# A change to a kernel

A Trainium2 kernel in Tile. Each change is traced through the code before it is run; then its result is given, and at the end why.

## The inputs

From the reference program:

~~~python
D_MODEL = 1024
BATCH = 1
SEQ = 1024
DEPTH = 2
N_MIXERS = 2
N_MLA_LAYERS = (DEPTH + 1) // 2
N_GMLP_LAYERS = DEPTH // 2
MLA_HEADS = 8
QK_NOPE_DIM = 128
QK_ROPE_DIM = 64
V_HEAD_DIM = 128
Q_LORA_RANK = 384
KV_LORA_RANK = 256
ROPE_BASE = 10000.0
Q_BLOCK = 128
GMLP_CHUNK = 128
GMLP_HALF = 2 * D_MODEL
GMLP_GROUPS = 8
GMLP_GROUP_DIM = GMLP_HALF // GMLP_GROUPS
D_FF = 4 * D_MODEL
PLE_DIM = 256
NORM_EPS = 1e-6
MAX_POS_OFFSET = 4096
kernel_name = "hybrid_mla_chunked_gmlp_trunk"
_first_inputs = setup_inputs
_narrow_inputs = setup_inputs
~~~

The reference program's inputs, by name, type and shape:

~~~text
x: float32 [1, 1024, 1024]
p: float32 [2, 1, 1024, 256]
positions: int32 [1, 1024]
norm_mix: float32 [2, 1024]
norm_ffn: float32 [2, 1024]
norm_ple: float32 [2, 1024]
mla_w_down: float32 [1, 1024, 704]
mla_q_lora_g: float32 [1, 384]
mla_kv_lora_g: float32 [1, 256]
mla_w_uq: float32 [1, 384, 1536]
mla_w_ukv: float32 [1, 256, 2048]
mla_q_nope_g: float32 [1, 128]
mla_q_rope_g: float32 [1, 64]
mla_k_nope_g: float32 [1, 128]
mla_k_rope_g: float32 [1, 64]
mla_w_out: float32 [1, 1024, 1024]
gmlp_w_in: float32 [1, 1024, 4096]
gmlp_ln_g: float32 [1, 2048]
gmlp_ln_b: float32 [1, 2048]
gmlp_w_s: float32 [1, 8, 128, 128]
gmlp_b_s: float32 [1, 8, 128]
gmlp_w_out: float32 [1, 2048, 1024]
ffn_w_up: float32 [2, 1024, 4096]
ffn_w_down: float32 [2, 4096, 1024]
ple_w_gate: float32 [2, 1024, 1024]
ple_w_proj: float32 [2, 256, 1024]
~~~

## The kernel

This version passes the check below. Parts that the changes do not touch are left out, as marked.

~~~python
from contextlib import ExitStack
import concourse.bass as bass
import concourse.tile as tile
from concourse import mybir
from concourse.masks import make_identity
from concourse._compat import with_exitstack
F32 = mybir.dt.float32
F32R = mybir.dt.float32r
BF16 = mybir.dt.bfloat16
I32 = mybir.dt.int32
AF = mybir.ActivationFunctionType
ALU = mybir.AluOpType
AX = mybir.AxisListType
P = 128
T = 1024
D = 1024
KT = D // P
NB = T // P
H = 8
ND = 128
RD = 64
QL = 384
KL = 256
LAT = QL + KL + RD
FF = 4096
GH = 2048
EPS = 1e-6
SCALE = (ND + RD) ** -0.5
NEG = -1e30
QB, PB = 2, 2
LEAD = 304
LNEXP = "natural_log_exp_and_others"
HALF_PI = 1.5707963267948966
TWO_PI = 6.283185307179586
@with_exitstack
def trunk(ctx: ExitStack, tc: tile.TileContext, I, out):
    nc = tc.nc
    V, S, G, PE = nc.vector, nc.scalar, nc.gpsimd, nc.tensor
    const = ctx.enter_context(tc.tile_pool(name="const", bufs=1))
    pa = ctx.enter_context(tc.tile_pool(name="pa", bufs=2))
    ph = ctx.enter_context(tc.tile_pool(name="ph", bufs=8))
    pw = ctx.enter_context(tc.tile_pool(name="pw", bufs=8))
    pr = ctx.enter_context(tc.tile_pool(name="pr", bufs=3))
    pt = ctx.enter_context(tc.tile_pool(name="pt", bufs=4))
    pb = ctx.enter_context(tc.tile_pool(name="pb", bufs=1))
    ps = ctx.enter_context(tc.tile_pool(name="ps", bufs=2, space=bass.MemoryType.PSUM))
    pd = ctx.enter_context(tc.tile_pool(name="pd", bufs=1, space=bass.MemoryType.DRAM))
    def psg(name):
        return ps.tile([P, 1024], F32, tag="g", name=name, bufs=2)
    def pso(name):
        return ps.tile([P, 512], F32, tag="o", name=name, bufs=4)
    def tmp(name, shape=None, dt=F32):
        return pt.tile(shape or [P, 1024], dt, tag="t", name=name)
    def mm(o, l, r, start, stop):
        PE.matmul(o, l, r, start=start, stop=stop)
    def f32(ap):
        return ap.bitcast(F32)
    idf = const.tile([P, P], F32, name="idf")
    make_identity(nc, idf)
    onesr = const.tile([P, P], F32R, name="onesr")
    epst = const.tile([P, 1], F32, name="epst")
# ... lines 62 to 65 left out
    G.memset(const.tile([P, LEAD], F32, name="lead"), 0.0)
    NG = 3 * 2 * KT + 2
    gT = const.tile([P, NG], F32, name="gT")
    gqk = const.tile([P, 1], F32, name="gqk")
    def gains_in(pool, parts, name, eng):
        nr = sum(n for _, n in parts)
        raw = pool.tile([nr, P], F32, name=f"graw{name}")
        r0 = 0
        for src, n in parts:
            eng.dma_start(raw[r0:r0 + n], src)
            r0 += n
        return raw, nr
    def gains_turn(raw, nr, c0):
        gps = pso(f"gps{c0}")
        PE.transpose(gps[:, :nr], raw, idf[:nr, :nr])
        V.tensor_copy(gT[:, c0:c0 + nr], gps[:, :nr])
    gains_turn(*gains_in(const, [(I["norm_mix"].rearrange("l (k p) -> (l k) p", p=P), 16)], "a", nc.sync), 0)
    def gain(kind, layer):
        o = kind * 16 + layer * 8
        return [gT[:, o + k:o + k + 1] for k in range(KT)]
    cnt = [0]
    def split(hi, lo, src):
        S.copy(hi, src)
        V.tensor_tensor(lo, src, f32(hi), op=ALU.subtract)
    def load_block(w, k0, f0, nk=4, nf=256):
        cnt[0] += 1
        i = cnt[0]
        raw = pr.tile([P, nk, nf], F32, tag="raw", name=f"raw{i}")
        nc.sync.dma_start(raw, w[k0 * P:(k0 + nk) * P, f0:f0 + nf].rearrange("(k p) f -> p k f", p=P))
        hi = pw.tile([P, nk, nf], F32R, tag="w", name=f"wh{i}")
        lo = pw.tile([P, nk, nf], F32R, tag="w", name=f"wl{i}")
        split(hi, lo, raw)
        return hi, lo
    def load_packed(w, k0, f0, nk, nf):
        cnt[0] += 1
        i = cnt[0]
        raw = pr.tile([P, nk, nf], F32, tag="raw", name=f"raw{i}")
        nc.sync.dma_start(raw, w[k0 * P:(k0 + nk) * P, f0:f0 + nf].rearrange("(k p) f -> p k f", p=P))
        both = pw.tile([P, 2, nk, nf], F32R, tag="w", name=f"wb{i}")
        split(both[:, 0], both[:, 1], raw)
        return both[:, 0], both[:, 1]
    par = [0]
    CS = [slice(0, 512), slice(512, T)]
    def gemm(blocks, rhs, f, name, seq=False, only=None):
        if only is not None:
            acc = {only: pso(name)}
            units = [(acc[only], CS[only])]
            csets = [(only,)]
        else:
            par[0] ^= 1
            if par[0]:
                full = psg(name)
                acc = [full[:, CS[c]] for c in range(2)]
                units = [(full, slice(0, T))] if not seq else [(acc[c], CS[c]) for c in range(2)]
            else:
                acc = [pso(f"{name}_{c}") for c in range(2)]
                units = [(acc[c], CS[c]) for c in range(2)]
            csets = [(0,), (1,)] if seq else [(0, 1)]
        nk = len(rhs)
        w = [(hi[:, kk, f * P:(f + 1) * P], lo[:, kk, f * P:(f + 1) * P]) for hi, lo in blocks for kk in range(hi.shape[1])]
        for cset in csets:
            for k, (wh, wl) in enumerate(w):
                for c in cset:
                    mm(acc[c], wh, rhs[k][c][0], k == 0, False)
                for c in cset:
                    mm(acc[c], wh, rhs[k][c][1], False, False)
                for c in cset:
                    mm(acc[c], wl, rhs[k][c][0], False, k == nk - 1)
        return units
    def chunked(hi, lo, n):
        return [[(hi[:, k, CS[c]], lo[:, k, CS[c]]) for c in range(2)] for k in range(n)]
    class Norm:
        def __init__(self, name, gains):
            self.name, self.g = name, gains
            self.hn = [[None, None] for _ in range(KT)]
            self.n = [0, 0]
            self.acc = self.rb = self.r = None
            self.shl, self.st = {}, {}
        def add(self, k, c, hk):
            self.add_split(k, c, hk)
            self.add_square(k, c, hk)
        def add_split(self, k, c, hk):
            n = f"{self.name}_{k}{c}"
            hi = phn.tile([P, 512], F32R, tag="hn", name=f"{n}h")
            lo = phn.tile([P, 512], F32R, tag="hn", name=f"{n}l")
            S.activation(hi, hk, AF.Copy, scale=self.g[k])
            V.scalar_tensor_tensor(lo, hk, self.g[k], f32(hi), op0=ALU.mult, op1=ALU.subtract)
            self.hn[k][c] = (hi, lo)
        def add_square(self, k, c, hk):
            n = f"{self.name}_{k}{c}"
            if self.acc is None:
                self.acc = pb.tile([P, T], F32, tag="acc", name=f"{self.name}_acc")
            acc = self.acc[:, CS[c]]
            if self.n[c] == 0:
                S.activation(acc, hk, AF.Square)
            else:
                sq = tmp(f"{n}sq")[:, :512]
                S.activation(sq, hk, AF.Square)
                V.tensor_tensor(acc, sq, acc, op=ALU.add)
            self.n[c] += 1
        def halve(self, c):
            acc = self.acc[:, CS[c]]
            shl = tmp(f"{self.name}{c}_shl", [P, 2, 512], F32R)
            self.last = S.copy(shl[:, 0], acc)
            V.tensor_tensor(shl[:, 1], acc, f32(shl[:, 0]), op=ALU.subtract)
            self.shl[c] = shl
        def sums(self, c, st):
            if c not in self.shl:
                self.halve(c)
            shl = self.shl[c]
            mm(st, onesr, shl[:, 0], True, False)
            mm(st, onesr, shl[:, 1], False, True)
            self.st[c] = st
        def roots(self, *chunks):
            if self.rb is None:
                self.rb = pb.tile([P, T], F32, tag="rb", name=f"{self.name}_rb")
            with tc.issue_after(self.last.ins):
                table = S.preload_act_table_set(LNEXP)
            for c in chunks:
                rb, st = self.rb[:, CS[c]], self.st[c]
                with tc.issue_after(table.ins):
                    S.activation(rb, st, AF.Ln, bias=epst, scale=1.0 / D)
                vr = tmp(f"{self.name}{c}_vr", [P, 2, 512])
                v, rr = vr[:, 0], vr[:, 1]
                S.activation(v, st, AF.Identity, bias=epst, scale=1.0 / D)
                S.activation(rb, rb, AF.Exp, scale=-0.5)
                S.activation(rr, rb, AF.Square)
                V.scalar_tensor_tensor(v, v, -0.5, rr, op0=ALU.mult, op1=ALU.mult)
                V.scalar_tensor_tensor(rb, v, 1.5, rb, op0=ALU.add, op1=ALU.mult)
        def finish(self, c, st):
            self.sums(c, st)
            self.roots(c)
        def tokens(self, c, pp=None):
            if self.r is None:
                self.r = const.tile([P, NB], F32, tag="rtok", name=f"{self.name}_r")
            if pp is None:
                pp = pso(f"{self.name}_tok{c}")
            for b in range(4):
                PE.transpose(pp[:, b * P:(b + 1) * P], self.rb[:, (c * 4 + b) * P:(c * 4 + b + 1) * P], idf)
            V.tensor_copy(self.r[:, c * 4:c * 4 + 4], pp.rearrange("p (b q) -> p b q", q=P)[:, :, 0])
    halves = {}
    def ffn(i, h, nrm, nxt, late):
        up, down = I["ffn_w_up"][i], I["ffn_w_down"][i]
        for s in range(FF // 512):
            ah = pa.tile([P, 4, T], F32R, tag="a", name=f"f{i}_ah{s}")
            al = pa.tile([P, 4, T], F32R, tag="a", name=f"f{i}_al{s}")
            for g in range(2):
                f0 = s * 512 + g * 256
                bl = [load_block(up, k0, f0) for k0 in (0, 4)]
                for f in range(2):
                    units = gemm(bl, nrm.hn, f, f"f{i}u{s}{g}{f}")
                    if nrm.rb is None:
                        for c in range(2):
                            nrm.sums(c, pso(f"f{i}st{c}"))
                        nrm.roots(0, 1)
                    rb = nrm.rb
                    t = tmp(f"f{i}t{s}{g}{f}")
                    k = 2 * g + f
                    for u, c in units:
                        V.scalar_tensor_tensor(t[:, c], u, 0.0, rb[:, c], op0=ALU.max, op1=ALU.mult)
                        S.activation(t[:, c], t[:, c], AF.Square)
                        S.copy(ah[:, k, c], t[:, c])
                        V.tensor_tensor(al[:, k, c], t[:, c], f32(ah[:, k, c]), op=ALU.subtract)
            rhs = chunked(ah, al, 4)
            if s == 1:
                halves[i] = p_split(i)
            if s < FF // 512 - 1:
                down_slice(down, 4 * s, rhs, h, f"f{i}d{s}", None)
            else:
                down_sweeps(down, 4 * s, rhs, h, f"f{i}d{s}", nxt, late)
    def down_slice(w, k0, rhs, h, name, nxt, seq=False):
        for q in range(4):
            bl = [load_block(w, k0, q * 256)]
            for f in range(2):
                j = 2 * q + f
                for u, c in gemm(bl, rhs, f, f"{name}{j}", seq and j == 0):
                    V.tensor_tensor(h[j][:, c], u, h[j][:, c], op=ALU.add)
                if nxt is not None:
                    for c in range(2):
                        nxt.add(j, c, h[j][:, CS[c]])
    def down_sweeps(w, k0, rhs, h, name, nxt, late):
        for c in range(2):
            for j in range(KT):
                bl = [load_packed(w, k0, j * P, 4, P)]
                for u, cs in gemm(bl, rhs, 0, f"{name}{j}{c}", only=c):
                    V.tensor_tensor(h[j][:, cs], u, h[j][:, cs], op=ALU.add)
                nxt.add(j, c, h[j][:, CS[c]])
                if c == 1:
                    if j == 1:
                        nxt.halve(0)
                    if j == 3:
                        nxt.sums(0, pso(f"{name}st"))
                        nxt.roots(0)
                        late()
    def p_split(i):
        pth = pb.tile([P, 2, T], F32R, tag="pth", name=f"pth{i}")
        ptl = pb.tile([P, 2, T], F32R, tag="ptl", name=f"ptl{i}")
        for hf in range(2):
            raw = pr.tile([P, 4, 256], F32, tag="raw", name=f"praw{i}{hf}")
            nc.sync.dma_start(raw, I["p"][i, 0, hf * 512:(hf + 1) * 512, :].rearrange("(b p) f -> p b f", p=P))
            for k in range(2):
                pp = pso(f"pp{i}{hf}{k}")
                for b in range(4):
                    PE.transpose(pp[:, b * P:(b + 1) * P], raw[:, b, k * P:(k + 1) * P], idf)
                split(pth[:, k, CS[hf]], ptl[:, k, CS[hf]], pp)
        return pth, ptl
    def ple(i, h, nrm, nxt, pth, ptl):
        wg, wp = I["ple_w_gate"][i], I["ple_w_proj"][i]
        sig = [pa.tile([P, 4, T], F32, tag="a", name=f"sig{i}{j}") for j in range(2)]
        def gate(j, c):
            bl = [load_block(wg, 0, j * P, nk=8, nf=P)]
            for u, cs in gemm(bl, nrm.hn, 0, f"pg{i}{j}{c}", only=c):
                if j == 0 and c == 1:
                    nrm.finish(1, psg(f"pst{i}")[:, :512])
                sg = sig[j // 4][:, j % 4, cs]
                V.tensor_tensor(sg, u, nrm.rb[:, cs], op=ALU.mult)
                S.activation(sg, sg, AF.Sigmoid)
        wj = {}
        def proj(j, c):
            if c == 0:
                wj[j] = [load_packed(wp, 0, j * P, 2, P)]
            for u, cs in gemm(wj[j], rhs, 0, f"pj{i}{j}{c}", only=c):
                sg = sig[j // 4][:, j % 4, cs]
                V.tensor_tensor(sg, u, sg, op=ALU.mult)
                G.tensor_tensor(h[j][:, cs], sg, h[j][:, cs], op=ALU.add)
                if c == 0:
                    nxt.add_split(j, c, h[j][:, cs])
                nxt.add_square(j, c, h[j][:, cs])
        rhs = chunked(pth, ptl, 2)
        for j in range(KT):
            gate(j, 0)
        for j in range(KT):
            proj(j, 0)
            gate(j, 1)
            if j > 0:
                proj(j - 1, 1)
        proj(KT - 1, 1)
    def load_cols(w, f0, name, slots):
        nf = 256 if slots == "w" else 512
        if slots == "w":
            parts = [tuple(pw.tile([P, 4, 256], F32R, tag="w", name=f"{name}{x}{j}") for x in "hl") for j in range(2)]
            ks = [0, 4]
        elif slots == "a":
            dst = [pa.tile([P, 8, 512], F32R, tag="a", name=f"{name}{x}") for x in "hl"]
            parts = [(dst[0][:, 2 * j:2 * j + 2], dst[1][:, 2 * j:2 * j + 2]) for j in range(4)]
            ks = [0, 2, 4, 6]
        else:
            dst = [pb.tile([P, 4, 512], F32R, tag=f"pt{x}", name=f"{name}{x}") for x in "hl"]
            parts = [(dst[0][:, 2 * j:2 * j + 2], dst[1][:, 2 * j:2 * j + 2]) for j in range(2)]
            parts += [tuple(pw.tile([P, 2, 512], F32R, tag="w", name=f"{name}{x}{j}") for x in "hl") for j in range(2)]
            ks = [4, 6, 0, 2]
        for k0, (hi, lo) in zip(ks, parts):
            nk = hi.shape[1]
            raw = pr.tile([P, nk, nf], F32, tag="raw", name=f"{name}r{k0}")
            nc.sync.dma_start(raw, w[k0 * P:(k0 + nk) * P, f0:f0 + nf].rearrange("(k p) f -> p k f", p=P))
            split(hi, lo, raw)
            yield [(k0 + k, hi[:, k], lo[:, k]) for k in range(nk)]
    def gmlp(h, nrm, nxt):
        w_in, w_out = I["gmlp_w_in"][0], I["gmlp_w_out"][0]
        vpark = pd.tile([NB, P, GH], F32, name="vpark")
        vst = tmp("vst", [P, NB, 5, 6])
        def proj_mm(o, w, b):
            c, bs = b // 4, slice((b % 4) * P, (b % 4 + 1) * P)
            for x, (k, wh, wl) in enumerate(w):
                rh, rl = nrm.hn[k][c]
                mm(o, rh[:, bs], wh, x == 0, False)
                mm(o, rh[:, bs], wl, False, False)
                mm(o, rl[:, bs], wh, False, x == KT - 1)
        def spatial_weights():
            wr = pr.tile([P, 8, P], F32, tag="raw", name="wsraw")
            nc.sync.dma_start(wr, I["gmlp_w_s"][0].rearrange("g t s -> t g s"))
            G.affine_select(out=wr, in_=wr, compare_op=ALU.is_ge, fill=0.0, base=0,
                            pattern=[[0, 8], [-1, P]], channel_multiplier=1)
            wsh = pb.tile([P, 8, P], F32R, tag="acc", name="wsh")
            wsl = pb.tile([P, 8, P], F32R, tag="rb", name="wsl")
            for hf in range(2):
                pp = pso(f"wsp{hf}")
                for g in range(4):
# ... lines 344 to 350 left out
            bst = const.tile([P, 8], F32, name="bst")
# ... lines 352 to 355 left out
        def stats(cc, b, o):
            _, f0, nf = plan[cc]
            t = tmp(f"vg{cc}{b}")[:, :nf]
            last = S.activation(t, o, AF.Gelu_apprx_tanh, scale=nrm.r[:, b:b + 1])
            V.bn_stats(vst[:, b, cc], t)
            G.dma_start(vpark[b, :, f0:f0 + nf], t)
            return last
        for cc, (_, f0, nf) in enumerate(plan):
# ... lines 364 to 395 left out
        mv = const.tile([P, NB, 2], F32, name="mv")
# ... lines 397 to 399 left out
        for gp in range(4):
# ... lines 401 to 406 left out
            yh, yl = (pa.tile([P, 4, T], F32R, tag="a", name=f"y{x}{gp}") for x in "hl")
            vhl = tmp(f"vhl{gp}", [P, 2, 512], F32R)
            us, vr = {}, {}
            def prep(b):
                if b % 2 == 0:
                    vr[0] = pr.tile([P, 2, 512], F32, tag="raw", name=f"vr{gp}{b}")
                    nc.sync.dma_start(vr[0], vpark[b:b + 2, :, f0:f0 + 512].rearrange("b p f -> p b f"))
                v = vr[0][:, b % 2]
                V.tensor_scalar(v, v, mv[:, b, 0:1], rs[:, b:b + 1], op0=ALU.subtract, op1=ALU.mult)
                G.tensor_tensor(v, v, gb[:, 0], op=ALU.mult)
                G.tensor_tensor(v, v, gb[:, 1], op=ALU.add)
                split(vhl[:, 0], vhl[:, 1], v)
            def unit(b):
                o = pso(f"up{gp}{b}")
                proj_mm(o, w, b)
                if b % 2 == 0:
                    us[b] = us[b + 1] = tmp(f"u{gp}{b}", [P, 2, 512])
                S.activation(us[b][:, b % 2], o, AF.Gelu_apprx_tanh, scale=r[:, b:b + 1])
            def spatial(b):
# ... lines 426 to 433 left out
                for e in range(2):
                    g = 2 * gp + e
                    es = slice(e * 256, (e + 1) * 256)
                    V.scalar_tensor_tensor(u[:, es], o[:, es], bst[:, g:g + 1], u[:, es], op0=ALU.add, op1=ALU.mult)
            def turn_y(b):
                u = us.pop(b)[:, b % 2]
                pp = pso(f"yp{gp}{b}")
                for j in range(4):
                    PE.transpose(pp[:, j * P:(j + 1) * P], u[:, j * P:(j + 1) * P], idf)
                bs = slice(b * P, (b + 1) * P)
                split(yh[:, :, bs], yl[:, :, bs], pp.rearrange("p (j t) -> p j t", t=P))
            for b in range(NB + 2):
                if b >= 2:
# ... lines 447 to 453 left out
            down_slice(w_out, 4 * gp, chunked(yh, yl, 4), h, f"go{gp}", nxt if gp == 3 else None, seq=True)
    def ple_out(i, h, nrm):
        wg, wp = I["ple_w_gate"][i], I["ple_w_proj"][i]
        def weights(q):
            f0 = q * 256
            both = tmp(f"ewp{q}", [P, 2, 2, 256], F32R)
            raw = pr.tile([P, 2, 256], F32, tag="raw", name=f"ewpr{q}")
            nc.sync.dma_start(raw, wp[:, f0:f0 + 256].rearrange("(k p) f -> p k f", p=P))
            split(both[:, 0], both[:, 1], raw)
            pj = [(both[:, 0, k], both[:, 1, k]) for k in range(2)]
            if q % 2:
                t = pa.tile([P, 2, 8, 256], F32R, tag="a", name=f"ewg{q}")
                parts = [(t[:, 0, 4 * j:4 * j + 4], t[:, 1, 4 * j:4 * j + 4]) for j in range(2)]
            else:
                parts = [tuple(pw.tile([P, 4, 256], F32R, tag="w", name=f"ewg{q}{j}{x}") for x in "hl") for j in range(2)]
            gt = []
            for j, (hi, lo) in enumerate(parts):
                raw = pr.tile([P, 4, 256], F32, tag="raw", name=f"ewgr{q}{j}")
                nc.sync.dma_start(raw, wg[j * 512:(j + 1) * 512, f0:f0 + 256].rearrange("(k p) f -> p k f", p=P))
                split(hi, lo, raw)
                gt += [(hi[:, k], lo[:, k]) for k in range(4)]
            return pj, gt
        nw = weights(0)
        yield
        nrm.tokens(0)
        pth, ptl = halves[i]
        for q in range(4):
            pj, gt = nw
            for b in range(NB):
                if q < 3 and b == 4:
                    nw = weights(q + 1)
                bs = slice(b * P, (b + 1) * P)
                if b % 2:
                    o, o2 = pso(f"e{q}{b}"), pso(f"eh{q}{b}")
                    oh = o2[:, :256]
                else:
                    o = psg(f"e{q}{b}")
                    oh = o[:, 512:768]
                og, op = o[:, :256], o[:, 256:512]
                for k in range(2):
                    wh, wl = pj[k]
                    mm(op, pth[:, k, bs], wh, k == 0, False)
                    mm(op, pth[:, k, bs], wl, False, False)
                    mm(op, ptl[:, k, bs], wh, False, k == 1)
                for f in range(2):
                    PE.transpose(oh[:, f * P:(f + 1) * P], h[2 * q + f][:, bs], idf)
                hs = slice((b % 4) * P, (b % 4 + 1) * P)
                for k in range(KT):
                    rh, rl = nrm.hn[k][b // 4]
                    wh, wl = gt[k]
                    mm(og, rh[:, hs], wh, k == 0, False)
                    mm(og, rh[:, hs], wl, False, False)
                    mm(og, rl[:, hs], wh, False, k == KT - 1)
                if q == 0 and b == 2:
                    nrm.finish(1, pso("est1"))
                    nrm.tokens(1)
                t = tmp(f"et{q}{b}")[:, :256]
                S.activation(t, og, AF.Sigmoid, scale=nrm.r[:, b:b + 1])
                V.tensor_tensor(t, op, t, op=ALU.mult)
                V.tensor_tensor(t, oh, t, op=ALU.add)
                nc.sync.dma_start(out[0, bs, q * 256:(q + 1) * 256], t)
    def mla(h, park):
        w_down, w_uq, w_ukv, w_out = (I[n][0] for n in ("mla_w_down", "mla_w_uq", "mla_w_ukv", "mla_w_out"))
        with tc.tile_pool(name="pm", bufs=1) as pm:
            g0 = gain(0, 0)
            idr = pm.tile([P, P], F32R, name="idr")
            V.tensor_copy(idr, idf)
            idb = pm.tile([P, P], BF16, name="idb")
# ... lines 522 to 526 left out
            maskb = pm.tile([P, P], BF16, name="maskb")
            V.tensor_copy(maskb, maskf[:, :P])
            def small_loads():
                pi = pm.tile([NB, P], I32, name="posi")
                G.dma_start(pi, I["positions"].rearrange("o (b p) -> (o b) p", p=P))
                gq = pm.tile([P, 2, RD], F32, name="gq")
                G.dma_start(gq[:, 0], I["mla_q_rope_g"].broadcast_to([P, RD]))
                G.dma_start(gq[:, 1], I["mla_k_rope_g"].broadcast_to([P, RD]))
                inv = pm.tile([P, 32], F32, name="inv")
# ... lines 536 to 542 left out
            def load_x(b):
                xraw[b] = pr.tile([P, D], F32, tag="raw", name=f"x{b}")
                nc.sync.dma_start(xraw[b], I["x"][0, b * P:(b + 1) * P, :])
            gb, pi, gq, inv = small_loads()
            load_x(0)
            wraw = [pa.tile([P, 4, LAT], F32, tag="a", name=f"wdraw{j}") for j in range(2)]
# ... lines 549 to 553 left out
            def down_weight(k):
                if k < 4:
                    hi = ph.tile([P, LAT], F32R, tag="h", name=f"wdh{k}")
                    lo = ph.tile([P, LAT], F32R, tag="h", name=f"wdl{k}")
                elif k < 6:
                    hi = pm.tile([P, LAT], F32R, tag="pt", name=f"wdh{k}", bufs=4)
                    lo = pm.tile([P, LAT], F32R, tag="pt", name=f"wdl{k}", bufs=4)
                elif k < 7:
                    hi = pw.tile([P, LAT], F32R, tag="w", name=f"wdh{k}")
                    lo = pw.tile([P, LAT], F32R, tag="w", name=f"wdl{k}")
                else:
                    both = pm.tile([P, 2, LAT], F32R, tag="kt", name="wdk7")
# ... lines 566 to 574 left out
            glat = pb.tile([P, QL + KL], F32, tag="rb", name="glat")
# ... lines 576 to 578 left out
            c4 = [pa.tile([P, 4, T], F32R, tag="a", name=f"c4{x}") for x in "hl"]
            c1 = pb.tile([P, 2, T], F32R, tag="pth", name="c1")
            ct = [(c4[0][:, k], c4[1][:, k]) for k in range(4)] + [(c1[:, 0], c1[:, 1])]
            kr = pb.tile([P, NB, RD], F32, tag="acc", name="kr")
# ... lines 583 to 585 left out
            def block_x(b):
# ... lines 587 to 591 left out
                xh = pm.tile([P, KT, P], F32R, tag="q", name=f"xh{b}", bufs=QB)
                xl = pm.tile([P, KT, P], F32R, tag="p", name=f"xl{b}", bufs=PB)
# ... lines 594 to 605 left out
            def square_x(b, x, xh, xl):
                bs = slice(b * P, (b + 1) * P)
                ss0 = const.tile([P, 1], F32, tag="ss0", name=f"ss0{b}", bufs=3)
                xs = tmp(f"xs{b}")
                S.activation(xs, x, AF.Square, scale=1.0 / 32.0, accum_out=ss0)
                G.tensor_tensor(xs, f32(xh).rearrange("p k t -> p (k t)"), f32(xl).rearrange("p k t -> p (k t)"), op=ALU.add)
                G.dma_start(park[:, :, bs].rearrange("k p t -> p k t"), xs.rearrange("p (k t) -> p k t", t=P))
                ss0s[b] = ss0
            def block_lat(b):
                xh, xl = xhl.pop(b)
                lp = psg(f"lat{b}")
                A, B = lp[:, :QL], lp[:, 512:512 + KL + RD]
# ... lines 618 to 633 left out
                ss = const.tile([P, 4], F32, tag="ssl", name=f"ssl{b}", bufs=2)
# ... lines 635 to 637 left out
                v0 = const.tile([P, 1], F32, tag="v0", name=f"v0{b}", bufs=2)
# ... lines 639 to 645 left out
            def block_c(b):
                bs = slice(b * P, (b + 1) * P)
                lat = lats.pop(b)
                cp, cq = pso(f"cp{b}"), pso(f"cq{b}")
                for k in range(4):
                    PE.transpose(cp[:, k * P:(k + 1) * P], lat[:, k * P:(k + 1) * P], idf)
                PE.transpose(cq[:, :P], lat[:, 4 * P:5 * P], idf)
                cpv = cp.rearrange("p (k t) -> p k t", t=P)
                S.copy(c4[0][:, :, bs], cpv)
                V.tensor_tensor(c4[1][:, :, bs], cpv, f32(c4[0][:, :, bs]), op=ALU.subtract)
                S.copy(c1[:, 0, bs], cq[:, :P])
                V.tensor_tensor(c1[:, 1, bs], cq[:, :P], f32(c1[:, 0, bs]), op=ALU.subtract)
            def drain(*gens):
                live = list(gens)
                n = 0
                while live:
                    for j, g in list(enumerate(gens)):
                        if g in live and n >= 3 * j and next(g, True):
                            live.remove(g)
                    n += 1
            krt = pb.tile([P, T], F32R, tag="rb", name="krt")
            def rotary_key(hf):
                hb = slice(hf * 4, hf * 4 + 4)
                kd = tmp(f"kd{hf}")
# ... lines 670 to 678 left out
                return khl
            def turn_key(hf, khl):
                kp = pso(f"krp{hf}").bitcast(F32R)
                for b in range(4):
                    PE.transpose(kp[:, b * P:(b + 1) * P], khl[:, b].rearrange("p a d -> p (a d)"), idr)
                S.copy(krt[:, CS[hf]], f32(kp))
            kT, vt, qt, prob, O, proj, pts = ({} for _ in range(7))
            qb = pm.tile([P, NB, ND + RD], F32, tag="qb", name="qb")
            wq, wkv = {}, {}
            def head_split(hi, lo, raw):
                G.tensor_scalar(hi, raw, 1.0, 1.0, op0=ALU.mult, op1=ALU.mult)
                G.tensor_tensor(lo, raw, f32(hi), op=ALU.subtract)
            def q_weights(hp, part):
                n = 384
                nk = 2 - part
                raw = pr.tile([P, nk, n], F32, tag="raw", name=f"qw{hp}{part}")
                nc.sync.dma_start(raw, w_uq[part * 256:part * 256 + nk * P, hp * n:(hp + 1) * n].rearrange("(k p) f -> p k f", p=P))
                if part == 0:
                    hi, lo = (pw.tile([P, 2, n], F32R, tag="w", name=f"qw{x}{hp}") for x in "hl")
# ... lines 698 to 700 left out
                else:
                    both = pw.tile([P, 2, n], F32R, tag="w", name=f"qw2{hp}")
                    head_split(both[:, 0], both[:, 1], raw[:, 0])
                    wq[hp].append((both[:, 0], both[:, 1]))
            def kv_weights(hd):
                raw = pr.tile([P, 2, 256], F32, tag="raw", name=f"kvw{hd}")
                nc.sync.dma_start(raw, w_ukv[:, hd * 256:(hd + 1) * 256].rearrange("(k p) f -> p k f", p=P))
                both = pw.tile([P, 2, 2, 256], F32R, tag="w", name=f"kvb{hd}")
                head_split(both[:, 0], both[:, 1], raw)
                wkv[hd] = [(both[:, 0, k], both[:, 1, k]) for k in range(2)]
            def product(o, bs, w, k0):
                for k, (wh, wl) in enumerate(w):
                    ch, cl = ct[k0 + k]
                    mm(o, ch[:, bs], wh, k == 0, False)
                    mm(o, ch[:, bs], wl, False, False)
                    mm(o, cl[:, bs], wh, False, k == len(w) - 1)
            def project(hd, p):
                if p == 0:
                    kT[hd] = pm.tile([P, 2, T], F32R, tag="kt", name=f"kT{hd}")
# ... lines 720 to 730 left out
                vv = pm.tile([P, 2, 256], F32R, tag="v", name=f"v{u}", bufs=8)
# ... lines 732 to 746 left out
                ss = const.tile([P, 6], F32, tag="ssq", name=f"ssq{u}", bufs=3)
# ... lines 748 to 758 left out
                def gmul(o, a, b):
                    G.tensor_tensor(o, a, b, op=ALU.mult)
# ... lines 761 to 766 left out
            tab = pb.tile([P, 4, NB, RD], F32, tag="ptl", name="tab")
            def rotary():
                with tc.issue_after(rope_tables(tab, pos, gq, inv).ins):
                    table.append(S.preload_act_table_set(LNEXP))
                gains_turn(*gb, 16)
                V.scalar_tensor_tensor(gqk, gT[:, 48:49], SCALE, gT[:, 49:50], op0=ALU.mult, op1=ALU.mult)
# ... lines 773 to 775 left out
            pf = pm.tile([NB, P], F32, name="posf")
# ... lines 777 to 779 left out
            pos = const.tile([P, NB], F32, name="pos")
# ... lines 781 to 800 left out
            def turn(hd, p):
# ... lines 802 to 814 left out
                q = pm.tile([P, 2, 2, 256], F32R, tag="q", name=f"q{u}", bufs=QB)
# ... lines 816 to 819 left out
            def prob_tile(name):
                np_[0] += 1
                if np_[0] % 3 == 0:
                    return pb.tile([P, T], F32, tag="acc", name=name)
                return pm.tile([P, T], F32, tag="p", name=name, bufs=PB)
            def scores(hd, p, rows):
                q = qt[hd, p]
                kh, kl = kT[hd][:, 0], kT[hd][:, 1]
                for i in rows:
# ... lines 829 to 846 left out
                    sm = const.tile([P, 4], F32, tag="sm", name=f"sm{u}", bufs=4)
# ... lines 848 to 854 left out
            def turn_p(hd, p, groups):
                pp = [prob[hd, 2 * p + i] for i in range(2)]
                res = pts.setdefault((hd, p), [])
                for g in groups:
# ... lines 859 to 869 left out
                    pt_ = pm.tile([P, 2, 512], F32R, tag="pt", name=f"pt{hd}{p}{g}", bufs=4)
# ... lines 871 to 873 left out
            def values(hd, p):
# ... lines 875 to 890 left out
                if p == 0:
                    O[hd] = ph.tile([P, T], F32, tag="h", name=f"O{hd}")
# ... lines 893 to 896 left out
            for x in range(1, nu + 3):
# ... lines 898 to 919 left out
                if x == nu:
                    oh, ol = (pa.tile([P, 4, T], F32R, tag="a", name=f"o4{x}") for x in "hl")
# ... lines 922 to 925 left out
                    for k in range(KT):
                        t = ph.tile([P, T], F32, tag="h", name=f"h{k}")
# ... lines 928 to 933 left out
    def rope_tables(tab, pos, gq, inv):
        MAGIC = 12582912.0
# ... lines 936 to 940 left out
        V.tensor_tensor(a, pos.unsqueeze(2).broadcast_to([P, NB, 32]), inv.unsqueeze(1).broadcast_to([P, NB, 32]), op=ALU.mult)
        V.tensor_scalar(b, a, 1.0 / TWO_PI, MAGIC, op0=ALU.mult, op1=ALU.add)
        V.tensor_scalar(b, b, MAGIC, None, op0=ALU.subtract)
        for cst in (c1, c2, c3):
            V.scalar_tensor_tensor(a, b, -cst, a, op0=ALU.mult, op1=ALU.add)
        hp = const.tile([P, 1], F32, name="hp")
        G.memset(hp, HALF_PI)
        S.activation(c, a, AF.Abs)
        with tc.issue_after(S.activation(b, a, AF.Sin, scale=0.5).ins):
            last = S.activation(c, c, AF.Sin, scale=-0.5, bias=hp)
        V.tensor_tensor(a, b, b, op=ALU.mult)
        V.tensor_scalar(a, a, -2.0, 1.0, op0=ALU.mult, op1=ALU.add)
        V.scalar_tensor_tensor(d, b, 2.0, c, op0=ALU.mult, op1=ALU.mult)
# ... lines 954 to 963 left out
    def rsqrt_small(ss, eps, name):
        n = ss.shape[1]
        v, r, t = (const.tile([P, 8], F32, tag=f"rs{x}", name=f"{name}{x}", bufs=3)[:, :n] for x in "vrt")
        V.tensor_scalar(v, ss, eps, None, op0=ALU.add)
        S.activation(r, v, AF.Ln)
        S.activation(r, r, AF.Exp, scale=-0.5)
        V.tensor_tensor(t, r, r, op=ALU.mult)
        V.scalar_tensor_tensor(t, v, -0.5, t, op0=ALU.mult, op1=ALU.mult)
        V.scalar_tensor_tensor(r, t, 1.5, r, op0=ALU.add, op1=ALU.mult)
        return r
    park = pd.tile([KT, P, T], F32, name="park")
    def wo_first(rhs, h):
        w = I["mla_w_out"][0]
        for q in range(4):
            bl = [load_block(w, 0, q * 256)]
            for f in range(2):
                j = 2 * q + f
                for u, c in gemm(bl, rhs, f, f"wo0{j}"):
                    V.tensor_tensor(h[j][:, c], u, h[j][:, c], op=ALU.add)
                yield
    O, h, filler = mla(None, park)
    for _ in filler:
        pass
    phn = ctx.enter_context(tc.tile_pool(name="phn", bufs=32))
    n1 = Norm("n1", gain(1, 0))
    rhs1 = []
    for k in range(4, 8):
        pair = []
        for c in range(2):
            oh = phn.tile([P, 512], F32R, tag="hn", name=f"oh{k}{c}")
            ol = phn.tile([P, 512], F32R, tag="hn", name=f"ol{k}{c}")
            split(oh, ol, O[k][:, CS[c]])
            pair.append((oh, ol))
        rhs1.append(pair)
    down_slice(I["mla_w_out"][0], 4, rhs1, h, "wo1", n1)
    n2 = Norm("n2", gain(2, 0))
    ffn(0, h, n1, n2, lambda: None)
    n3 = Norm("n3", gain(0, 1))
    ple(0, h, n2, n3, *halves[0])
    n4 = Norm("n4", gain(1, 1))
    gmlp(h, n3, n4)
    n5 = Norm("n5", gain(2, 1))
    last = ple_out(1, h, n5)
    ffn(1, h, n4, n5, lambda: next(last))
    next(last, None)
_INS = ["x", "p", "positions", "norm_mix", "norm_ffn", "norm_ple", "mla_w_down", "mla_q_lora_g", "mla_kv_lora_g",
        "mla_w_uq", "mla_w_ukv", "mla_q_nope_g", "mla_q_rope_g", "mla_k_nope_g", "mla_k_rope_g", "mla_w_out",
        "gmlp_w_in", "gmlp_ln_g", "gmlp_ln_b", "gmlp_w_s", "gmlp_b_s", "gmlp_w_out", "ffn_w_up", "ffn_w_down",
        "ple_w_gate", "ple_w_proj"]
_OUTS = [((1, 1024, 1024), "float32")]
def kernel(**inputs):
# ... lines 1015 to 1021 left out
    for name in _INS:
        a = _np.ascontiguousarray(inputs[name])
        arrays[f"in_{name}_dram"] = a
        args[name] = nc.dram_tensor(f"in_{name}_dram", a.shape, _mybir.dt.from_np(a.dtype), kind="ExternalInput").ap()
    outs = []
    for i, (shape, dtype) in enumerate(_OUTS):
        dt = _mybir.dt.from_np(_np.dtype(dtype))
        outs.append(nc.dram_tensor(f"out_{i}_dram", shape, dt, kind="ExternalOutput").ap())
# ... lines 1030 to 1034 left out
~~~

## The check

Each version is built for the chip and then run in the instruction-level simulator with its race detector on. The run must end, and the outputs must be finite and agree with the reference within bounds. A version can fail by a data race, a semaphore race, a deadlock, NaN or inf, wrong values, a read of memory that it has not written, or a refusal by the build. The simulator fills memory that was never written with NaN and refuses most reads of bytes that still belong to an earlier tile. Tile gives a tile its slot at its first write; tiles of one tag take their slots in the order in which the code first writes them, while other ready work may be reordered; a deadlock over slots is found when the kernel is built.

## Change 1, to the kernel above

~~~diff
--- before.py
+++ after.py
@@ -203,46 +203,261 @@
             for b in range(4):
                 PE.transpose(pp[:, b * P:(b + 1) * P], self.rb[:, (c * 4 + b) * P:(c * 4 + b + 1) * P], idf)
             V.tensor_copy(self.r[:, c * 4:c * 4 + 4], pp.rearrange("p (b q) -> p b q", q=P)[:, :, 0])
+    class NormX(Norm):
+        def __init__(self, name, gains, place, early):
+            super().__init__(name, gains)
+            self.place, self.early = place, early
+            self.x = {c: [None] * 4 for c in ("B11", "B12", "B21", "B22", "T1", "T2", "T3", "T4")}
+            self.kept = {}
+            self.hpark = pd.tile([KT, P, T], F32, name=f"{name}_hpark")
+        def put(self, c, q, src):
+            hi, lo = self.place(self.name, c, q)
+            split(hi, lo, src)
+            self.x[c][q] = (hi, lo)
+        def add_pair(self, q, h):
+            n = f"{self.name}_{q}"
+            u = [tmp(f"{n}u{e}", [P, 2, 512]) for e in range(2)]
+            for e in range(2):
+                S.activation(u[e].rearrange("p c t -> p (c t)"), h[2 * q + e], AF.Copy, scale=self.g[2 * q + e])
+            a = tmp(f"{n}a", [P, 2, 512])
+            b = pw.tile([P, 2, 512], F32, tag="w", name=f"{n}b")
+            G.tensor_tensor(a[:, 0], u[0][:, 1], u[0][:, 0], op=ALU.subtract)
+            V.tensor_tensor(b[:, 0], u[1][:, 1], u[0][:, 1], op=ALU.subtract)
+            self.put("B21", q, u[1][:, 0])
+            self.put("B11", q, u[0][:, 0])
+            V.tensor_tensor(a[:, 1], u[1][:, 1], a[:, 0], op=ALU.subtract)
+            self.put("T1", q, a[:, 0])
+            V.tensor_tensor(b[:, 1], u[1][:, 0], a[:, 1], op=ALU.subtract)
+            self.put("T2", q, a[:, 1])
+            self.put("B22", q, u[1][:, 1])
+            for c, src in (("T3", b[:, 0]), ("T4", b[:, 1])):
+                if c in self.early:
+                    self.put(c, q, src)
+                else:
+                    self.kept[c, q] = src
+            for e in range(2):
+                k = 2 * q + e
+                if self.acc is None:
+                    self.acc = pb.tile([P, T], F32, tag="acc", name=f"{self.name}_acc")
+                    S.activation(self.acc, h[k], AF.Square)
+                else:
+                    sq = tmp(f"{n}sq{e}")
+                    S.activation(sq, h[k], AF.Square)
+                    G.tensor_tensor(self.acc, sq, self.acc, op=ALU.add)
+                nc.sync.dma_start(self.hpark[k], h[k])
+        def rest(self):
+            for c in ("T3", "T4"):
+                for q in range(4):
+                    if (c, q) in self.kept:
+                        self.put(c, q, self.kept.pop((c, q)))
+    tiles = {}
+    def part(pool, tag, shape, name, idx):
+        if name not in tiles:
+            tiles[name] = pool.tile(shape, F32R, tag=tag, name=name)
+        return tiles[name][:, idx]
+    def single(name, c, q):
+        return tuple(phn.tile([P, 512], F32R, tag="hn", name=f"{name}{c}{q}{x}") for x in "hl")
+    def halved(name, c, q):
+        t = part(pb, "pth" if q < 2 else "ptl", [P, 2, 2, 512], f"{name}{c}_{q // 2}", q % 2)
+        return t[:, 0], t[:, 1]
+    def whole(name, c, q):
+        t = part(pa, "a", [P, 4, 2, 512], f"{name}{c}", q)
+        return t[:, 0], t[:, 1]
+    def place0(name, c, q):
+        return {"T1": halved, "T2": whole, "B22": whole}.get(c, single)(name, c, q)
+    def place1(name, c, q):
+        return {"T1": halved, "T3": whole, "T4": whole}.get(c, single)(name, c, q)
+    wslot = [0]
+    def wino_weights(w, f0):
+        name = f"wx{cnt[0]}_"
+        cnt[0] += 1
+        raw = []
+        for j in range(2):
+            r = pr.tile([P, 4, 256], F32, tag="raw", name=f"{name}r{j}")
+            nc.sync.dma_start(r, w[j * 512:(j + 1) * 512, f0:f0 + 256].rearrange("(k p) f -> p k f", p=P))
+            raw.append(r.rearrange("p (q e) (g f) -> p q e g f", e=2, g=2))
+        def quad(j, e, g):
+            return raw[j][:, :, e, g, :]
+        sa, sb = (ph.tile([P, 2, 4, 128], F32, tag="h", name=f"{name}s{x}") for x in "ab")
+        for j in range(2):
+            js = slice(2 * j, 2 * j + 2)
+            G.tensor_tensor(sa[:, 0, js], quad(j, 0, 1), quad(j, 1, 1), op=ALU.add)
+        for j in range(2):
+            js = slice(2 * j, 2 * j + 2)
+            G.tensor_tensor(sa[:, 1, js], sa[:, 0, js], quad(j, 0, 0), op=ALU.subtract)
+        for j in range(2):
+            js = slice(2 * j, 2 * j + 2)
+            G.tensor_tensor(sb[:, 0, js], quad(j, 1, 0), sa[:, 1, js], op=ALU.subtract)
+        for j in range(2):
+            js = slice(2 * j, 2 * j + 2)
+            G.tensor_tensor(sb[:, 1, js], quad(j, 0, 0), quad(j, 0, 1), op=ALU.subtract)
+        for what in ("A12", "A11", "S1", "S2", "S4", "S3", "A22"):
+            wslot[0] = (wslot[0] + 1) % 12
+            pool, tag = (ph, "h") if wslot[0] % 12 < 4 else (pw, "w")
+            t = pool.tile([P, 2, 4, 128], F32R, tag=tag, name=f"{name}{what}")
+            if what[0] == "A":
+                e, g = int(what[2]) - 1, int(what[1]) - 1
+                for j in range(2):
+                    js = slice(2 * j, 2 * j + 2)
+                    split(t[:, 0, js], t[:, 1, js], quad(j, e, g))
+            else:
+                src = {"S1": sa[:, 0], "S2": sa[:, 1], "S4": sb[:, 0], "S3": sb[:, 1]}[what]
+                split(t[:, 0], t[:, 1], src)
+            yield t
+    PRODUCTS = [("B21", "y"), ("B11", "x"), ("T1", "z"), ("T2", "x"), ("B22", "z"), ("T3", "x"), ("T4", "x")]
+    OPENS = {0, 1, 2}
+    def product_x(o, t, xs, first, qs=range(4)):
+        for q in qs:
+            hi, lo = xs[q]
+            wh, wl = t[:, 0, q], t[:, 1, q]
+            st = first and q == 0
+            for l, r, x, y in ((wh, hi, st, False), (wh, lo, False, False), (wl, hi, False, q == 3)):
+                PE.matmul(o, l, r, start=x, stop=y, skip_group_check=not first)
+    def wino_up(w, F, nrm, first, nm, out, side):
+        gen, ready = first
+        nfp = F // 256
+        late = None
+        for n in range(nfp):
+            u = f"{nm}{n}"
+            nxt = wino_weights(w, (n + 1) * 256) if n + 1 < nfp else None
+            wt = list(ready)
+            ready = []
+            g = psg(f"{u}g")
+            bank = {"x": g[:, CS[0]], "z": g[:, CS[1]], "y": pso(f"{u}y")}
+            e0 = tmp(f"{u}e", [P, 2, 512])
+            e1 = pe.tile([P, 512], F32, tag="e", name=f"{u}u2")
+            row = [tmp(f"{u}a{x}", [P, 2, 512]) for x in range(2)]
+            def weight(i):
+                while len(wt) <= i:
+                    wt.append(next(gen))
+                return wt[i]
+            def run(i, qs=range(4)):
+                c, b = PRODUCTS[i]
+                product_x(bank[b], weight(i), nrm.x[c], i in OPENS, qs)
+            def prepare():
+                if nxt is not None:
+                    ready.append(next(nxt))
+            def scale():
+                if nrm.rb is None:
+                    for c in range(2):
+                        nrm.sums(c, pso(f"{u}st{c}"))
+                    nrm.roots(0, 1)
+                return nrm.rb
+            if n == 0:
+                for qs in (range(3), range(3, 4)):
+                    for i in range(3):
+                        run(i, qs)
+                scale()
+            else:
+                run(0)
+            S.copy(e0[:, 0], bank["y"])
+            if late is not None:
+                late()
+            prepare()
+            if n > 0:
+                run(1)
+            V.tensor_tensor(row[0][:, 0], bank["x"], e0[:, 0], op=ALU.add)
+            prepare()
+            if n > 0:
+                run(2)
+            S.copy(e0[:, 1], bank["z"])
+            prepare()
+            run(3)
+            S.copy(e1, bank["x"])
+            prepare()
+            run(4)
+            V.tensor_tensor(row[0][:, 1], bank["z"], e1, op=ALU.add)
+            rb = scale()
+            r0 = row[0].rearrange("p c t -> p (c t)")
+            V.scalar_tensor_tensor(r0, r0, 0.0, rb, op0=ALU.max, op1=ALU.mult)
+            S.activation(r0, r0, AF.Square)
+            out(2 * n, r0)
+            prepare()
+            run(5)
+            V.tensor_tensor(row[1][:, 1], bank["x"], e0[:, 1], op=ALU.add)
+            V.scalar_tensor_tensor(row[1][:, 1], row[1][:, 1], 0.0, rb[:, CS[1]], op0=ALU.max, op1=ALU.mult)
+            S.activation(row[1][:, 1], row[1][:, 1], AF.Square)
+            prepare()
+            side(n)
+            def late(n=n, run=run, bank=bank, row=row, rb=rb, prepare=prepare):
+                run(6)
+                V.scalar_tensor_tensor(row[1][:, 0], bank["x"], 0.0, rb[:, CS[0]], op0=ALU.max, op1=ALU.mult)
+                S.activation(row[1][:, 0], row[1][:, 0], AF.Square)
+                out(2 * n + 1, row[1].rearrange("p c t -> p (c t)"))
+            prepare()
+            gen = nxt
+        late()
     halves = {}
-    def ffn(i, h, nrm, nxt, late):
+    NS = FF // 512
+    def ffn(i, nrm, nxt, late, first, h=None):
         up, down = I["ffn_w_up"][i], I["ffn_w_down"][i]
-        for s in range(FF // 512):
-            ah = pa.tile([P, 4, T], F32R, tag="a", name=f"f{i}_ah{s}")
-            al = pa.tile([P, 4, T], F32R, tag="a", name=f"f{i}_al{s}")
-            for g in range(2):
-                f0 = s * 512 + g * 256
-                bl = [load_block(up, k0, f0) for k0 in (0, 4)]
-                for f in range(2):
-                    units = gemm(bl, nrm.hn, f, f"f{i}u{s}{g}{f}")
-                    if nrm.rb is None:
-                        for c in range(2):
-                            nrm.sums(c, pso(f"f{i}st{c}"))
-                        nrm.roots(0, 1)
-                    rb = nrm.rb
-                    t = tmp(f"f{i}t{s}{g}{f}")
-                    k = 2 * g + f
-                    for u, c in units:
-                        V.scalar_tensor_tensor(t[:, c], u, 0.0, rb[:, c], op0=ALU.max, op1=ALU.mult)
-                        S.activation(t[:, c], t[:, c], AF.Square)
-                        S.copy(ah[:, k, c], t[:, c])
-                        V.tensor_tensor(al[:, k, c], t[:, c], f32(ah[:, k, c]), op=ALU.subtract)
-            rhs = chunked(ah, al, 4)
+        apark = pd.tile([FF // P, P, T], F32, name=f"f{i}_apark")
+        def out(k, row):
+            nc.sync.dma_start(apark[k], row)
+        def slice_in(s):
+            rhs = []
+            if s % 2:
+                ah, al = (pa.tile([P, 4, T], F32R, tag="a", name=f"f{i}_a{x}{s}") for x in "hl")
+            for k in range(4):
+                raw = pr.tile([P, T], F32, tag="raw", name=f"f{i}ar{s}{k}")
+                nc.sync.dma_start(raw, apark[4 * s + k])
+                if s % 2:
+                    split(ah[:, k], al[:, k], raw)
+                    rhs.append([(ah[:, k, CS[c]], al[:, k, CS[c]]) for c in range(2)])
+                else:
+                    row = []
+                    for c in range(2):
+                        hi, lo = (phn.tile([P, 512], F32R, tag="hn", name=f"f{i}a{s}{k}{c}{x}") for x in "hl")
+                        split(hi, lo, raw[:, CS[c]])
+                        row.append((hi, lo))
+                    rhs.append(row)
+                yield rhs
+        gen = [slice_in(0)]
+        rhs = []
+        def side(n):
+            if n == FF // 256 - 1:
+                for _ in range(4):
+                    rhs.append(next(gen[0]))
+        wino_up(up, FF, nrm, first, f"f{i}u", out, side)
+        cur = rhs[-1]
+        h = [] if h is None else h
+        for s in range(NS):
             if s == 1:
                 halves[i] = p_split(i)
-            if s < FF // 512 - 1:
-                down_slice(down, 4 * s, rhs, h, f"f{i}d{s}", None)
+            more = slice_in(s + 1) if s + 1 < NS else None
+            got = []
+            def step(j):
+                if s == 0:
+                    h.append(ph.tile([P, T], F32, tag="h", name=f"f{i}h{j}"))
+                    nc.sync.dma_start(h[j], nrm.hpark[j])
+                if more is not None and j % 2 == 1:
+                    got.append(next(more))
+            if s < NS - 1:
+                down_slice(down, 4 * s, cur, h, f"f{i}d{s}", None, before=step)
+                cur = got[-1]
             else:
-                down_sweeps(down, 4 * s, rhs, h, f"f{i}d{s}", nxt, late)
-    def down_slice(w, k0, rhs, h, name, nxt, seq=False):
+                down_sweeps(down, 4 * s, cur, h, f"f{i}d{s}", nxt, late)
+        return h
+    def down_slice(w, k0, rhs, h, name, nxt, seq=False, before=None, after=None):
         for q in range(4):
             bl = [load_block(w, k0, q * 256)]
             for f in range(2):
                 j = 2 * q + f
+                if before is not None:
+                    before(j)
                 for u, c in gemm(bl, rhs, f, f"{name}{j}", seq and j == 0):
                     V.tensor_tensor(h[j][:, c], u, h[j][:, c], op=ALU.add)
-                if nxt is not None:
-                    for c in range(2):
-                        nxt.add(j, c, h[j][:, CS[c]])
+                if nxt is not None and j % 2:
+                    nxt.add_pair(j // 2, h)
+                if after is not None:
+                    after(j)
+    def up_first(w):
+        gen = wino_weights(w, 0)
+        ready = []
+        def after(j):
+            if j >= 3:
+                ready.append(next(gen))
+        return gen, ready, after
     def down_sweeps(w, k0, rhs, h, name, nxt, late):
         for c in range(2):
             for j in range(KT):
@@ -320,7 +535,7 @@
             nc.sync.dma_start(raw, w[k0 * P:(k0 + nk) * P, f0:f0 + nf].rearrange("(k p) f -> p k f", p=P))
             split(hi, lo, raw)
             yield [(k0 + k, hi[:, k], lo[:, k]) for k in range(nk)]
-    def gmlp(h, nrm, nxt):
+    def gmlp(h, nrm, nxt, after):
         w_in, w_out = I["gmlp_w_in"][0], I["gmlp_w_out"][0]
         vpark = pd.tile([NB, P, GH], F32, name="vpark")
         vst = tmp("vst", [P, NB, 5, 6])
@@ -451,7 +666,8 @@
                     prep(b - 1)
                 if b >= 2:
                     turn_y(b - 2)
-            down_slice(w_out, 4 * gp, chunked(yh, yl, 4), h, f"go{gp}", nxt if gp == 3 else None, seq=True)
+            down_slice(w_out, 4 * gp, chunked(yh, yl, 4), h, f"go{gp}", nxt if gp == 3 else None, seq=True,
+                       after=after if gp == 3 else None)
     def ple_out(i, h, nrm):
         wg, wp = I["ple_w_gate"][i], I["ple_w_proj"][i]
         def weights(q):
@@ -985,7 +1201,8 @@
     for _ in filler:
         pass
     phn = ctx.enter_context(tc.tile_pool(name="phn", bufs=32))
-    n1 = Norm("n1", gain(1, 0))
+    pe = ctx.enter_context(tc.tile_pool(name="pe", bufs=1))
+    n1 = NormX("n1", gain(1, 0), place0, ("T2", "B22"))
     rhs1 = []
     for k in range(4, 8):
         pair = []
@@ -995,16 +1212,21 @@
             split(oh, ol, O[k][:, CS[c]])
             pair.append((oh, ol))
         rhs1.append(pair)
-    down_slice(I["mla_w_out"][0], 4, rhs1, h, "wo1", n1)
+    gen, ready, after = up_first(I["ffn_w_up"][0])
+    down_slice(I["mla_w_out"][0], 4, rhs1, h, "wo1", n1, after=after)
+    n1.rest()
     n2 = Norm("n2", gain(2, 0))
-    ffn(0, h, n1, n2, lambda: None)
+    h = ffn(0, n1, n2, lambda: None, (gen, ready))
     n3 = Norm("n3", gain(0, 1))
     ple(0, h, n2, n3, *halves[0])
-    n4 = Norm("n4", gain(1, 1))
-    gmlp(h, n3, n4)
+    n4 = NormX("n4", gain(1, 1), place1, ())
+    gen, ready, after = up_first(I["ffn_w_up"][1])
+    gmlp(h, n3, n4, after)
+    n4.rest()
     n5 = Norm("n5", gain(2, 1))
-    last = ple_out(1, h, n5)
-    ffn(1, h, n4, n5, lambda: next(last))
+    hf = []
+    last = ple_out(1, hf, n5)
+    ffn(1, n4, n5, lambda: next(last), (gen, ready), hf)
     next(last, None)
 _INS = ["x", "p", "positions", "norm_mix", "norm_ffn", "norm_ple", "mla_w_down", "mla_q_lora_g", "mla_kv_lora_g",
         "mla_w_uq", "mla_w_ukv", "mla_q_nope_g", "mla_q_rope_g", "mla_k_nope_g", "mla_k_rope_g", "mla_w_out",
~~~

### Trace

1. The diff, hunk by hunk.
   - `NormX`: a norm that stores seven operand blocks (tags `hn`, `a`, `pth`, `ptl`), keeps a `pw` tile `b` per pair, and parks `h` in DRAM `hpark`.
   - `wino_weights`: two `raw` tiles, `sa`/`sb` in `ph`, seven weights in `ph`/`pw`.
   - `product_x`, `wino_up`: seven products into banks x, z (a `psg` tile) and y (`pso`), with the last product deferred through `late`.
   - `ffn`: rows parked in `apark`, read back by `slice_in`; `h` reloaded from `hpark`.
   - `down_slice`: `before`/`after` hooks and `add_pair`; `up_first` starts the weights early.
   - `gmlp` takes `after`; the main sequence gains pool `pe`, `NormX` and `rest()`.

2. Algebra. With A indexed (g,e) and B indexed (e,c), `quad(j, e, g)` gives S1 = A21+A22, S2 = S1−A11, S4 = A12−S2, S3 = A11−A21. From `add_pair`: T1 = B12−B11, T2 = B22−T1, T3 = `u[1][:, 1] - u[0][:, 1]` = B22−B12, T4 = B21−T2.
   - Bank y: A12·B21. Bank x: A11·B11, then +S2·T2, +S3·T3, +A22·T4. Bank z: S1·T1, then +S4·B22.
   - C11 = x(first)+y, C12 = z+x(second), C22 = x(third)+z(first), C21 = x(fourth). These are the seven-product identities, so the plan is right. C21 needs product 6, A22·T4, in the same bank x.

3. Flags. `OPENS` is {0,1,2}; the first matmul of each sets start on bank y, x or z. The Trainium skill's PSUM page says start clears one 2 KiB bank in the written quadrants. The three banks are distinct, so interleaving at n = 0 clears nothing of a neighbour. Products 3 to 6 run with start False and add. This holds as long as each lands in the bank opened for its own n.

4. Does `hn` fit its 32 buffers in n1? `rhs1` takes 4·2·2 = 16 and B21 and B11 take 16. T3 and T4 (16) come from `rest()`, after `wo1` has read `rhs1`. T2 and B22 take the two `a` slots, T1 takes `pth` and `ptl` at 8 KiB each. It fits exactly.

5. Does `h` fit in `ph`? At j = 3, `add_pair(1)` has parked h0 to h3, so `sa`, `sb` and A12 (wslot 1) find slots. j = 4 gives A11 (wslot 2), and j = 5 gives S1 (wslot 3) after h4 and h5 are parked. S2 and S4 (wslot 4, 5) go to `pw`. After that `pw` holds four `b`, two block tiles, S2 and S4: 8 of 8. No block.

6. n4 is tighter: 16 × 7 draws would leave wslot near 4, so A12 to S4 would all be `pw`. S2 at j = 6 then waits for the q = 3 block, released by the j = 7 matmuls, which do not need S2. S4 waits for `b`, released by `n4.rest()`, which writes `a` slots freed by `yh`, `yl`. Neither chain returns to the blocked write. No cycle follows from the printed lines.

7. `wino_up` closures. `run` is defined in the loop body and names `bank`, `weight` and `nrm`; `weight` names `wt` and `gen`. All are locals of `wino_up`, so the inner functions share one cell per name, and each trip rebinds the cell of all but `nrm`. `late` is declared `def late(n=n, run=run, bank=bank, row=row, rb=rb, prepare=prepare)`. The default `run=run` freezes the function object, not the cells that it looks up when called. When is `late` called?

8. Trip n = 0: `late` is None at its test, so nothing is run; the trip ends by defining `late`. Seven `prepare()` calls fill `ready` with n = 1's A12, A11, S1, S2, S4, S3, A22. Then `gen = nxt`.
   Trip n = 1: `wt = list(ready)`, `g = psg(...)`, `bank = {...}`, then `weight` and `run` are rebound. `run(0)` and the copy of y follow, and then `late()` of trip 0 calls `run(6)`. That old function evaluates `bank["x"]`, which is now n = 1's bank, and `weight(6)`, which is n = 1's A22. The matmul goes to the wrong bank with the wrong weight.
   Next, `V.scalar_tensor_tensor(row[1][:, 0], bank["x"], ...)` uses the default `bank`, so it reads trip 0's bank x. That holds A11·B11+S2·T2+S3·T3; A22·T4 is missing. Trip 0's A22 is never even generated, since its generator is dropped by `gen = nxt`.

9. Side effect on trip 1: the twelve matmuls land in n = 1's x bank before `run(1)`, with start False. They add onto whatever the slot held, or overwrite where bits are clear. `run(1)` then starts with start True on q = 0 and replaces it over all 512 columns and 128 partitions. Nothing copies the intermediate sum out. The stray matmuls therefore disappear, unless the simulator counts the accumulation itself as a read of the earlier tile's bytes; the Trainium skill only says that a matmul adds where the bit is set.

10. A middle trip, n = 8: `late` of trip 7 behaves the same way, multiplying trip 8's A22 into trip 8's bank. At the last, n = 15, the call after the loop finds `bank` and `wt` still those of trip 15, so only that C21 is right. In 15 of 16 feature pairs, half of the odd row (tokens 0 to 511) is C21 without A22·T4, in both FFNs.

11. Could the raws cycle? The first generator's A22 is never drawn, so its `raw` tiles are free after A11, and the next generator's two fit in `pr` with 3 buffers. Steady trips draw all seven before the next begins. `pt`: e0, two rows and one old row are at most four live. `e1` is read before its next write. `hpark` and `apark` are DRAM tiles whose writes and reads Tile orders.

12. Magnitude: the missing term is a full product of half the inputs, then goes through relu squared into the down projection and the output. It is finite, and far beyond rounding.

13. Weighing: the certain fault is step 8, on every schedule, because it is Python binding at build time. It yields finite wrong rows. A refusal over the stray accumulation of step 9 is possible and would come earlier, but is not established. Space cannot be totalled from printed lines. The forecast is wrong values.

Verdict before the run: it gives wrong values (chance of passing: 4 in 100).

### Result

The version read memory that it had not written, or went out of bounds.

~~~text
RuntimeError: Attempt to read data for psum tensor f0u1g_6389 (id: 378) accessed memory that's potentially conflicting with
  - wo16_6103 (line 49, id: 371)
~~~

## Trying a fix

Step 8, with step 9's reservation borne out: `f0u1g` is trip 1's bank tile, taking `wo16`'s slot, and the stray accumulation of trip 0's `run(6)` reads it before `run(1)` opens it. Each trip must keep its bank and weights, drawing A22 before the next generator's `raw` tiles.

~~~diff
--- before.py
+++ after.py
@@ -321,5 +321,5 @@
             u = f"{nm}{n}"
             nxt = wino_weights(w, (n + 1) * 256) if n + 1 < nfp else None
-            wt = list(ready)
+            wt = list(ready) + list(gen)
             ready = []
             g = psg(f"{u}g")
@@ -328,11 +328,7 @@
             e1 = pe.tile([P, 512], F32, tag="e", name=f"{u}u2")
             row = [tmp(f"{u}a{x}", [P, 2, 512]) for x in range(2)]
-            def weight(i):
-                while len(wt) <= i:
-                    wt.append(next(gen))
-                return wt[i]
-            def run(i, qs=range(4)):
+            def run(i, qs=range(4), bank=bank, wt=wt):
                 c, b = PRODUCTS[i]
-                product_x(bank[b], weight(i), nrm.x[c], i in OPENS, qs)
+                product_x(bank[b], wt[i], nrm.x[c], i in OPENS, qs)
             def prepare():
                 if nxt is not None:
~~~

Deferred products now use their own trip's bank and A22, so `run(1)` is the first write to each later x bank. `list(gen)` adds S3 and A22 at trip 0 and nothing afterwards. That frees the first `raw` pair before two more are needed among three buffers. At most eight weights stay live, within eight `pw` and eight `ph` slots. A hidden slot cycle or numerical loss remains possible, but the printed counts favour passing. Chance of passing: 77 in 100.

The patched version passed the check.

The pass confirms that banks and weights bound per trip end the refusal and give right values; the patched version was not run on a chip. It cures the fault. It gives up the lazy draw of S3 and A22: `list(gen)` puts both splits ahead of the first trip's products in code order. That this early draw is needed for the `raw` slots rests on the count, since no run tested it alone.

## Why change 1 failed

The check refuses most reads of bytes that still belong to an earlier tile, and by the Trainium skill's PSUM page a start-False matmul adds where the bit is set. Before the change, `gemm` opened each accumulator with `k == 0` in the call that made it, and no product outlived its call.

A chip would be harmed: in every trip but the last, `row[1][:, 0]` lacks A22·T4. The code settles that; not run.

The trace in hindsight. Steps 7 and 8 found the right lines. Step 9 named the read that was refused, but left it open: "unless the simulator counts the accumulation itself as a read". The error is in step 13, which called a refusal "not established" and forecast wrong values.

The check already said that most such reads are refused. Left unchecked was who held the slot. `psg` has `bufs=2`, and `down_slice` had just filled both through `gemm`, so an earlier tile with set bits lay under each. Trip 0's tile replaces one; trip 1's takes the other, and the deferred product reaches it before any start. That comes ahead of any output comparison.

Step 6's count is off by one for the failing version: with trip 0's A22 never drawn, the first FFN draws 6 + 15·7 = 111 weights, which leaves `wslot` at 3. A12 to S4 still fall in `pw`. The patched version does draw 112. Step 11's free `raw` tiles also rested on the undrawn A22; a repair that draws it has to count them again.

To carry over. When work is deferred through a closure into the next loop trip, check which names its inner functions look up at call time. If a start-False matmul then becomes the first touch of a PSUM tile, check which tile last held that slot.
